# A change to a kernel

A Trainium2 kernel in Tile for eight cores. Each change is traced through the code before it is run; then its result is given, and at the end why.

## The inputs

From the reference program:

~~~python
D_MODEL = 1024
BATCH = 1
SEQ = 256
DEPTH = 2
GRID_W = 64
CTX_LEN = 256
D_MIX = D_MODEL
NA_HEADS = 8
NA_HEAD_DIM = 64
NA_WIDTH = NA_HEADS * NA_HEAD_DIM
NA_KR = 8
NA_KC = 16
DN_HEAD_DIM = 128
DN_WIDTH = D_MIX - NA_WIDTH
DN_HEADS = DN_WIDTH // DN_HEAD_DIM
DN_CONV = 5
DN_CHUNK = 64
ROPE_THETA = 10000.0
D_FF_DENSE = 2816
N_EXPERTS = 8
TOP_K = 2
D_FF_EXPERT = 3584
N_DENSE = (DEPTH + 1) // 2
N_MOE = DEPTH // 2
DEEPNORM_ALPHA = (2.0 * DEPTH) ** 0.25
DEEPNORM_BETA = (8.0 * DEPTH) ** -0.25
P_IN = 3 * NA_WIDTH + 4 * DN_WIDTH + 4 * DN_HEADS
LN_EPS = 1e-5
RMS_EPS = 1e-6
kernel_name = 'hybrid_natten_gdn_moe_diffusion_block'
_drawn_inputs = setup_float32
def setup_float32(seed: int = 0) -> dict:
    key = jax.random.key(0)
    ks = jax.random.split(key, 32)
    f32 = jnp.float32
    D = D_MODEL
    def nrm(k, shape, s):
        return jax.random.normal(k, shape, f32) * s
    dt = jnp.exp(jax.random.uniform(ks[9], (DEPTH, 2, DN_HEADS), f32, math.log(1e-3), math.log(1e-1)))
    return {
        'x': nrm(ks[0], (BATCH, SEQ, D), 1.0),
        'c': nrm(ks[1], (BATCH, D), 1.0),
        'ctx': nrm(ks[2], (BATCH, CTX_LEN, D), 1.0),
        'c_ctx': nrm(ks[3], (D,), 1.0),
        'w_mod': nrm(ks[4], (DEPTH, D, 6 * D), 0.5 * D ** -0.5),
        'b_mod': nrm(ks[5], (DEPTH, 6 * D), 0.02),
        'w_in': nrm(ks[6], (DEPTH, D, P_IN), D ** -0.5),
        'dn_conv_w': nrm(ks[7], (DEPTH, DN_CONV, 3 * DN_WIDTH), DN_CONV ** -0.5),
        'dn_a_log': jnp.log(jax.random.uniform(ks[8], (DEPTH, 2, DN_HEADS), f32, 1.0, 16.0)),
        'dn_dt_bias': dt + jnp.log(-jnp.expm1(-dt)),
        'dn_norm_g': 1.0 + nrm(ks[10], (DEPTH, DN_HEAD_DIM), 0.02),
        'na_rpb': nrm(ks[11], (DEPTH, NA_HEADS, 2 * NA_KR - 1, 2 * NA_KC - 1), 0.1),
        'na_out_g': 1.0 + nrm(ks[12], (DEPTH, NA_WIDTH), 0.02),
        'w_out': nrm(ks[13], (DEPTH, D_MIX, D), DEEPNORM_BETA * D_MIX ** -0.5),
        'ln1_g': 1.0 + nrm(ks[14], (DEPTH, D), 0.02),
        'ln1_b': nrm(ks[15], (DEPTH, D), 0.02),
        'ln2_g': 1.0 + nrm(ks[16], (DEPTH, D), 0.02),
        'ln2_b': nrm(ks[17], (DEPTH, D), 0.02),
        'ffn_w_gate': nrm(ks[18], (N_DENSE, D, D_FF_DENSE), D ** -0.5),
        'ffn_w_up': nrm(ks[19], (N_DENSE, D, D_FF_DENSE), D ** -0.5),
        'ffn_w_down': nrm(ks[20], (N_DENSE, D_FF_DENSE, D), DEEPNORM_BETA * D_FF_DENSE ** -0.5),
        'moe_router': nrm(ks[21], (N_MOE, D, N_EXPERTS), D ** -0.5),
        'moe_w_gate': nrm(ks[22], (N_MOE, N_EXPERTS, D, D_FF_EXPERT), D ** -0.5),
        'moe_w_up': nrm(ks[23], (N_MOE, N_EXPERTS, D, D_FF_EXPERT), D ** -0.5),
        'moe_w_down': nrm(ks[24], (N_MOE, N_EXPERTS, D_FF_EXPERT, D), DEEPNORM_BETA * D_FF_EXPERT ** -0.5),
    }
def setup_float32(seed=0):
    import zlib
    import numpy as np
    out = dict(_drawn_inputs(seed))
    spreads = {}
    factors = {'b_mod': 3.564, 'dn_a_log': 4.161, 'dn_norm_g': 44.786, 'na_rpb': 8.0, 'na_out_g': 26.511}
    for name, (base, spread) in spreads.items():
        noise = np.random.default_rng([zlib.crc32(name.encode()), seed]).standard_normal(out[name].shape)
        drawn = base * np.exp(spread * noise) if base else spread * noise
        out[name] = __import__('jax').numpy.asarray(drawn.astype(out[name].dtype))
    for name, factor in factors.items():
        out[name] = (out[name] * factor).astype(out[name].dtype)
    return out
def setup_inputs():
    return {k: jnp.asarray(v).astype(jnp.bfloat16) for k, v in setup_float32(0).items()}
~~~

## The kernel

This version passes the check below. Parts that the changes do not touch are left out, as marked.

~~~python
import math
from contextlib import ExitStack
import ml_dtypes
import numpy as np
import concourse.bass as bass
import concourse.tile as tile
from concourse import mybir
BF = mybir.dt.bfloat16
F32 = mybir.dt.float32
AF = mybir.ActivationFunctionType
OP = mybir.AluOpType
AX = mybir.AxisListType
RG = [list(range(8))]
C8 = ("core_a", "core_b", "hbm")
ALPHA = 4.0 ** 0.25
NEG = -1e30
DEBUG = None
def input_shard_spec():
    return {
        "w_mod": (None, None, C8),
        "b_mod": (None, C8),
        "na_rpb": (None, C8, None, None),
        "ffn_w_gate": (None, None, C8),
        "ffn_w_up": (None, None, C8),
        "ffn_w_down": (None, C8, None),
        "moe_w_gate": (None, C8, None, None),
        "moe_w_up": (None, C8, None, None),
        "moe_w_down": (None, C8, None, None),
    }
def _consts():
    i = np.arange(128)
    ident = np.eye(128)
    ones = np.ones((128, 128))
    blk = lambda b: (i[:, None] // b == i[None, :] // b).astype(np.float32)
    bd16 = blk(16)
    m16 = blk(32) - blk(16)
    m32 = blk(64) - blk(32)
    m64 = blk(128) - blk(64)
    flip = np.zeros((128, 128))
    for p in range(128):
        flip[p, (p // 64) * 64 + 63 - p % 64] = 1
    qc = 63 - (i % 64)
    cs = np.clip(qc - 8, 0, 48)
    kc = np.arange(64)
    ok = (kc[None, :] >= cs[:, None]) & (kc[None, :] < cs[:, None] + 16)
    mrev = np.tile(np.where(ok, 0.0, NEG), (1, 4))
    cb = np.concatenate([ident, ones, bd16, m16, m32, m64, flip, mrev], 1).astype(ml_dtypes.bfloat16)
    inv = 10000.0 ** (-np.arange(32) / 32.0)
    cds, cfs = [], []
    for d in range(2):
        if d == 0:
            incl = (i[None, :] >= i[:, None]).astype(np.float32)
        else:
            incl = (i[None, :] <= i[:, None]).astype(np.float32)
        strict = incl * (1 - ident)
        rc, rs_ = [], []
        for s in range(2):
            c = s if d == 0 else 1 - s
            t = c * 128 + i
            ar = (t // 64)[:, None] * inv
            ac = (t % 64)[:, None] * inv
            rc.append(np.concatenate([np.cos(ar), np.cos(ar), np.cos(ac), np.cos(ac)], 1))
            rs_.append(np.concatenate([-np.sin(ar), np.sin(ar), -np.sin(ac), np.sin(ac)], 1))
        cds.append(np.concatenate([rc[0], rc[1], rs_[0], rs_[1]], 1))
        cfs.append(np.concatenate([incl, np.where(incl > 0, 0.0, NEG), -strict], 1))
    cd = np.concatenate(cds, 0).astype(ml_dtypes.bfloat16)
    cf = np.concatenate(cfs, 0).astype(np.float32)
    cg = np.concatenate([ident, ones], 1).astype(np.float32)
    return cb, cd, cf, cg
def kernel(tc, ins, outs):
    nc = tc.nc
    es = ExitStack()
    with es:
        _body(nc, tc, ins, outs, es)
def _body(nc, tc, ins, outs, es):
    pid = nc.partition_id()
    d = pid % 2
    h = pid // 2
    V, S, G, T = nc.vector, nc.scalar, nc.gpsimd, nc.tensor
    dma = nc.sync.dma_start
    cb_np, cd_np, cf_np, cg_np = _consts()
    cb_d = nc.inline_tensor(cb_np, "c_b")
    cd_d = nc.inline_tensor(cd_np, "c_d")
    cf_d = nc.inline_tensor(cf_np, "c_f")
    cg_d = nc.inline_tensor(cg_np, "c_g")
    cp = es.enter_context(tc.sbuf_pool(name="cp", bufs=1))
    pp = es.enter_context(tc.psum_pool(name="pp", bufs=8))
    def ps(shape, dt=F32):
        return pp.tile(shape, dt, name="ps", tag="ps")
    def xchg(out, in_, **pat):
        xchgs([out[:]], [(out[:], in_[:])], **pat)
    def xchgs(shared, pairs, **pat):
        with tc.collective(replica_groups=RG, shared_outs=shared, sems=1) as cc:
            (r,) = cc.sems
            inc = 0
            for o, i in pairs:
                inc += cc.remote_dma_broadcast_einops(o, i, remote_sem=r, **pat)
            cc.wait_inc(r, inc, acquire=shared)
    wmp = [None, None]
    cv = cp.tile([128, 2, 8], BF, name="cv")
    dma(out=cv[:, 0, :], in_=ins["c_ctx"][:].rearrange("(k p) -> p k", p=128))
    dma(out=cv[:, 1, :], in_=ins["c"][0].rearrange("(k p) -> p k", p=128))
    bm = cp.tile([128, 2, 6], BF, name="bm")
    for l in range(2):
        dma(out=bm[:, l, :], in_=ins["b_mod"][l].rearrange("(m p) -> p m", p=128))
    cb = cp.tile([128, 7 * 128 + 256], BF, name="cb")
    cd = cp.tile([128, 512], BF, name="cd")
    cf = cp.tile([128, 384], F32, name="cf")
    cg = cp.tile([128, 256], F32, name="cg")
    ident = cb[:, 0:128]
    onesb = cb[:, 128:256]
    LV = [cb[:, 256 + 128 * k:384 + 128 * k] for k in range(4)]
    flip = cb[:, 768:896]
    mrev = cb[:, 896:1152]
    incl, negm, sneg = cf[:, 0:128], cf[:, 128:256], cf[:, 256:384]
    identf, onesf = cg[:, 0:128], cg[:, 128:256]
    ct = cp.tile([128, 4], F32, name="ct")
    V.memset(ct[:, 0:1], 1e-6)
    V.memset(ct[:, 1:2], 1e-5)
    V.memset(ct[:, 2:3], 4e-6)
    V.memset(ct[:, 3:4], 1.0)
    e6, e5, e46, one = (ct[:, k:k + 1] for k in range(4))
    wm = [None, None]
    def load_wmod(l, pool):
        wm[l] = pool.tile([128, 8, 768], BF, name="wm", tag="wm")
        dma(out=wm[l][:], in_=ins["w_mod"][l].rearrange("(k p) f -> p k f", p=128))
    wmx = tc.sbuf_pool(name="wmp", bufs=1)
    wmpool = wmx.__enter__()
    load_wmod(0, wmpool)
    dma(out=cb[:], in_=cb_d[:])
    mod = [cp.tile([128, 8, 12], F32, name=f"mod{l}") for l in range(2)]
    scv = cp.tile([128, 8, 2], BF, name="scv")
    th0 = cp.tile([128, 2, 8], F32, name="th0")
    S.activation(th0[:], cv[:], AF.Tanh, scale=0.5)
    V.scalar_tensor_tensor(scv[:].rearrange("p k v -> p v k"), th0[:], 1.0, cv[:], OP.add, OP.mult)
    def do_mod(l):
        p = ps([128, 6, 2])
        for m in range(6):
            for k in range(8):
                T.matmul(p[:, m, :], wm[l][:, k, m * 128:(m + 1) * 128], scv[:, k, :], start=(k == 0), stop=(k == 7))
        snd = cp.tile([128, 12], F32, name=f"msnd{l}")
        V.scalar_tensor_tensor(snd[:].rearrange("p (m v) -> p m v", v=2), p[:], 0.5,
                               bm[:, l, :].unsqueeze(2).to_broadcast([128, 6, 2]), OP.mult, OP.add)
        xchg(mod[l], snd, repeat="R p c -> S p R c")
    def mv(l, j):
        return mod[l][:].rearrange("p r (m v) -> p (r m) v", v=2)[:, 8 * j:8 * j + 8, :]
    xp = tc.sbuf_pool(name="xp", bufs=1)
    xpool = xp.__enter__()
    xn_ = xpool.tile([128, 4, 1024], BF, name="xnat")
    dma(out=xn_[:, 0:2, :], in_=ins["ctx"][0].rearrange("(t p) f -> p t f", p=128))
    dma(out=xn_[:, 2:4, :], in_=ins["x"][0].rearrange("(t p) f -> p t f", p=128))
    xo_ = xpool.tile([64, 1024], BF, name="xonat")
    dma(out=xo_[0:32, :], in_=ins["ctx"][0][bass.ds(pid * 32, 32), :])
    dma(out=xo_[32:64, :], in_=ins["x"][0][bass.ds(pid * 32, 32), :])
    dma(out=cd[:], in_=cd_d[bass.ds(d * 128, 128), :])
    dma(out=cf[:], in_=cf_d[bass.ds(d * 128, 128), :])
    dma(out=cg[:], in_=cg_d[:])
    def load_mixer_w(l, pool, opool):
        w = {}
        src = ins["w_in"][l].rearrange("(k p) f -> p k f", p=128)
        w["dn"] = pool.tile([128, 8, 384], BF, name="wdn", tag="wdn")
        for g in range(3):
            dma(out=w["dn"][:, :, g * 128:(g + 1) * 128], in_=src[:, :, bass.ds(1536 + 512 * g + h * 128, 128)])
        w["vba"] = pool.tile([128, 8, 80], BF, name="wvba", tag="wvba")
        dma(out=w["vba"][:, :, 0:64], in_=src[:, :, bass.ds(1024 + pid * 64, 64)])
        dma(out=w["vba"][:, :, 64:80], in_=src[:, :, 3584:3600])
        w["qk"] = pool.tile([128, 8, 128], BF, name="wqk", tag="wqk")
        dma(out=w["qk"][:, :, 0:64], in_=src[:, :, bass.ds(pid * 64, 64)])
        dma(out=w["qk"][:, :, 64:128], in_=src[:, :, bass.ds(512 + pid * 64, 64)])
        w["cv"] = pool.tile([128, 3, 5], BF, name="wcv", tag="wcv")
        cvs = ins["dn_conv_w"][l].rearrange("j c -> c j")
        for g in range(3):
            dma(out=w["cv"][:, g, :], in_=cvs[bass.ds(512 * g + h * 128, 128), :], allow_slow_non_contiguous=True)
        w["da"] = pool.tile([128, 2], BF, name="wda", tag="wda")
        for q, nm in enumerate(("dn_dt_bias", "dn_a_log")):
            s_ = ins[nm][l].rearrange("a b -> (a b)")[bass.ds(d * 4 + h, 1)]
            dma(out=w["da"][:, q:q + 1], in_=bass.AP(tensor=s_.tensor, offset=s_.offset, ap=[[0, 128], [1, 1]]))
        w["rp"] = pool.tile([128, 2, 256], BF, name="wrp", tag="wrp")
        rt = ins["na_rpb"]
        for qt in range(2):
            for rr in range(2):
                r = 2 * qt + rr
                off = l * 465 + (7 - r) * 31 + 15 - 63
                dma(out=w["rp"][rr * 64:(rr + 1) * 64, qt, :].rearrange("p (a b) -> p a b", a=4),
                    in_=bass.AP(tensor=rt[0].tensor, offset=off, ap=[[1, 64], [31, 4], [1, 64]]))
        w["z"] = opool.tile([128, 8, 512], BF, name="wz", tag="wz")
        dma(out=w["z"][:], in_=src[:, :, 3072:3584])
        w["wna"] = opool.tile([64, 8, 1024], BF, name="wna", tag="wna")
        dma(out=w["wna"][:], in_=ins["w_out"][l][0:512, :].rearrange("(r p) f -> p r f", p=64))
        w["wdo"] = opool.tile([128, 4, 1024], BF, name="wdo", tag="wdo")
        dma(out=w["wdo"][:], in_=ins["w_out"][l][512:1024, :].rearrange("(r p) f -> p r f", p=128))
        return w
    lw = tc.sbuf_pool(name="lw0", bufs=1)
    lwp = lw.__enter__()
    w0 = load_mixer_w(0, lwp, lwp)
    vec = {}
    for nm in ("ln1_g", "ln1_b", "ln2_g", "ln2_b"):
        vec[nm] = cp.tile([128, 2, 8], BF, name="v" + nm)
        for l in range(2):
            dma(out=vec[nm][:, l, :], in_=ins[nm][l].rearrange("(k p) -> p k", p=128), allow_slow_non_contiguous=True)
    vec["dng"] = cp.tile([128, 2], BF, name="vdng")
    dma(out=vec["dng"][:], in_=ins["dn_norm_g"][:, :].rearrange("l p -> p l"), allow_slow_non_contiguous=True)
    vec["nag"] = cp.tile([64, 2, 8], BF, name="vnag")
    for l in range(2):
        dma(out=vec["nag"][:, l, :], in_=ins["na_out_g"][l].rearrange("(r p) -> p r", p=64), allow_slow_non_contiguous=True)
    dngh = cp.tile([128, 2], F32, name="dngh")
    V.tensor_scalar(dngh[:], vec["dng"][:], 0.5, None, OP.mult)
    rtr = cp.tile([128, 8, 8], BF, name="rtr")
    dma(out=rtr[:], in_=ins["moe_router"][0].rearrange("(k p) e -> p k e", p=128))
    fw = {}
    for nm in ("gate", "up"):
        fw[nm] = lwp.tile([128, 8, 352], BF, name="f" + nm)
        dma(out=fw[nm][:], in_=ins["ffn_w_" + nm][0].rearrange("(k p) f -> p k f", p=128))
    fw["down"] = lwp.tile([128, 3, 1024], BF, name="fdown")
# ... lines 215 to 217 left out
    xT = lwp.tile([128, 8, 512], BF, name="xT", tag="xT")
    xoT = cp.tile([128, 8, 64], F32, name="xoT")
    for k in range(8):
        p = ps([128, 4, 128], BF)
        for t in range(4):
            T.transpose(p[:, t, :], xn_[:, t, k * 128:(k + 1) * 128], ident)
        (V.tensor_copy if k % 2 else S.copy)(xT[:, k, :].rearrange("p (t c) -> p t c", t=4), p[:])
    p = ps([128, 8, 64], BF)
    for k in range(8):
        T.transpose(p[:, k, :], xo_[:, k * 128:(k + 1) * 128], cb[0:64, 0:64])
    V.tensor_copy(xoT[:], p[:])
    sc1p = cp.tile([128, 8, 2], F32, name="sc1p")
    V.tensor_scalar(sc1p[:], mv(0, 1), 1.0, None, OP.add)
    hT = lwp.tile([128, 8, 512], BF, name="hT", tag="hT")
    for k in range(8):
        for v in range(2):
            V.tensor_scalar(hT[:, k, v * 256:(v + 1) * 256], xT[:, k, v * 256:(v + 1) * 256],
                            sc1p[:, k, v:v + 1], mv(0, 0)[:, k, v:v + 1], OP.mult, OP.add)
    hown = cp.tile([128, 8, 64], BF, name="hown")
    tmpo = lwp.tile([128, 8, 64], F32, name="tmpo")
    def b32(ap):
        return ap.unsqueeze(3).to_broadcast([128, 8, 2, 32])
    def v4(t):
        return t[:].rearrange("p k (v t) -> p k v t", v=2)
    V.tensor_tensor(v4(tmpo), v4(xoT), b32(sc1p[:]), OP.mult)
    V.tensor_tensor(v4(hown), v4(tmpo), b32(mv(0, 0)), OP.add)
    xp.__exit__(None, None, None) if False else None
    dbg = DEBUG or {}
    def dump(name, ap):
        if name in dbg:
            shp = list(ap.shape)
            t = nc.dram_tensor("dbg_" + name, shp, ap.dtype, kind="ExternalOutput")
            nc.sync.dma_start(out=t[tuple(slice(None) for _ in shp)], in_=ap)
    dump("mod0", mod[0][:])
    dump("hT", hT[:])
    def mixer(l, w, rhs_all, rhs_lat, lhs_tile, h_own, pool):
        nW = 64 if l == 0 else 32
        nd = lambda nm, shape, dt=BF: pool.tile(shape, dt, name=nm, tag=nm)
# ... lines 256 to 258 left out
        for q in range(15):
            V.tensor_scalar(dg[:, q, :], ident, wcf[:, q:q + 1], None, OP.mult)
        V.tensor_tensor(w["rp"][:], w["rp"][:], mrev.unsqueeze(1).to_broadcast([128, 2, 256]), OP.add)
        pad = nd("pad", [128, 3, 2, 260])
        V.memset(pad[:, :, :, 0:2], 0.0)
        V.memset(pad[:, :, :, 258:260], 0.0)
        for g in range(3):
            p = ps([128, 512])
            for k in range(8):
                T.matmul(p[:], w["dn"][:, k, g * 128:(g + 1) * 128], rhs_all(k), start=(k == 0), stop=(k == 7))
            (V.tensor_copy if g == 1 else S.copy)(pad[:, g, :, 2:258], p[:].rearrange("p (v t) -> p v t", v=2))
        pv = ps([128, 4, 80])
        for ti in range(4):
# ... lines 272 to 275 left out
        V.tensor_copy(ba[:], pv[:, :, 64:80].rearrange("p t (w e) -> p t w e", w=2))
        S.copy(vsb[:], pv[:, :, 0:64])
        u = nd("u", [128, 4, 3, 128])
        uf = u[:].rearrange("p s g c -> p (s g c)")
        for ti in range(4):
# ... lines 281 to 286 left out
            tht = pool.tile([128, 384], F32, name="tht", tag="tht", bufs=2)
            pf = p[:].rearrange("p g c -> p (g c)")
            S.activation(tht[:], pf, AF.Tanh, scale=0.5)
            off = (2 * v + c) * 384 + d * (384 * (1 - 2 * c))
            V.scalar_tensor_tensor(uf[:, bass.ds(off, 384)], tht[:], 1.0, pf, OP.add, OP.mult)
        qT = nd("qT", [64, 512])
        kT = nd("kT", [64, 512])
        p = ps([64, 512])
        for k in range(8):
            T.matmul(p[:], w["qk"][:, k, 64:128], rhs_all(k), start=(k == 0), stop=(k == 7))
        S.copy(kT[:], p[:])
        if l == 0:
            p = ps([64, 512])
            for k in range(8):
                T.matmul(p[:], w["qk"][:, k, 0:64], rhs_all(k), start=(k == 0), stop=(k == 7))
            S.mul(qT[:], p[:], 0.125)
        else:
            p = ps([64, 256])
            for k in range(8):
                T.matmul(p[:], w["qk"][:, k, 0:64], rhs_lat(k), start=(k == 0), stop=(k == 7))
            S.mul(qT[:, 256:512], p[:], 0.125)
        pz = ps([128, 4, nW])
        for m in range(4):
# ... lines 310 to 312 left out
        tz = nd("tz", [128, 4, nW], F32)
        S.activation(tz[:], pz[:], AF.Tanh, scale=0.5)
        V.scalar_tensor_tensor(gz[:], tz[:], 1.0, pz[:], OP.add, OP.mult)
        V.tensor_scalar(gz[:], gz[:], dngh[:, l:l + 1], None, OP.mult)
# ... lines 317 to 338 left out
        pg = ps([128, 2, 4])
# ... lines 340 to 349 left out
        ET = nd("ET", [128, 4, 128], F32)
# ... lines 351 to 366 left out
        C_ = cd[:, 0:256].rearrange("p (s c) -> p s c", s=2)
        S_ = cd[:, 256:512].rearrange("p (s c) -> p s c", s=2)
# ... lines 369 to 421 left out
        def mm4(*terms):
            p = ps([128, 4, 128])
            for s in range(4):
                for n, (a, b) in enumerate(terms):
                    T.matmul(p[:, s, :], a if len(a.shape) == 2 else a[:, s, :], b[:, s, :],
                             start=(n == 0), stop=(n == len(terms) - 1))
            return p
        cnt = [0]
        def ev(nm, p):
            t = pool.tile([128, 4, 128], BF, name=nm, tag=nm)
            cnt[0] += 1
            if cnt[0] % 2:
                V.tensor_copy(t[:], p[:])
            else:
                S.copy(t[:], p[:])
            return t
# ... lines 438 to 447 left out
        for q in range(3):
            X = ev("X", mm4((Nl[:, q], Tm[:])))
# ... lines 450 to 463 left out
        for s in range(4):
# ... lines 465 to 469 left out
            vn = pool.tile([128, 128], BF, name="vn", tag="vn", bufs=2)
            V.tensor_copy(vn[:], p[:])
            if s < 3:
                p2 = ps([128, 128])
                T.matmul(p2[:], nat[:, s, 5, :], vn[:], start=True, stop=True)
                Sbn = pool.tile([128, 128], BF, name="Sb", tag="Sb", bufs=2)
                Sfn = pool.tile([128, 128], F32, name="Sf", tag="Sf", bufs=2)
# ... lines 477 to 498 left out
        for v, qt in jobs:
# ... lines 500 to 506 left out
            else:
                T.matmul(p[:, 0:256], q_, kT[:, 0:256], start=True, stop=True)
                nk = 2
            mx = pool.tile([128, 1], F32, name="mx", tag="mx", bufs=2)
            V.tensor_reduce(mx[:], p[:, 0:nk * 128], AX.X, OP.max, negate=True)
            pb = pool.tile([128, 512], BF, name="pb", tag="pb", bufs=2)
            rsum = pool.tile([128, 1], F32, name="rsum", tag="rsum", bufs=2)
            S.activation(pb[:, 0:nk * 128], p[:, 0:nk * 128], AF.Exp, bias=mx[:], accum_out=rsum[:])
            V.reciprocal(rsum[:], rsum[:])
            V.tensor_scalar(pb[:, 0:nk * 128], pb[:, 0:nk * 128], rsum[:], None, OP.mult)
            pt = ps([128, 4, 128], BF)
            for q in range(nk):
                T.transpose(pt[:, q, :], pb[:, q * 128:(q + 1) * 128], ident)
            dst = PTl if v == 1 else PTc
            (S.copy if qt else V.tensor_copy)(dst[:, 0:nk, qt * 128:(qt + 1) * 128], pt[:, 0:nk, :])
        for v in ((1, 0) if l == 0 else (1,)):
            p = ps([64, 256])
# ... lines 524 to 526 left out
            vo = v * 32 if l == 0 else 0
            S.copy(nas[:, :, vo:vo + 32], p[:].rearrange("p (s t) -> p s t", s=8))
        nar = nd("nar", [64, 8, nW])
        dump(f"nas{l}", nas[:])
# ... lines 531 to 535 left out
        for r in range(8):
            T.matmul(pn[:], onesb[0:64, 0:64], sqn[:, r, :], start=(r == 0), stop=(r == 7))
        rn = nd("rn", [64, nW], F32)
        S.activation(rn[:], pn[:], AF.Ln, scale=1.0 / 512, bias=e6[0:64])
        S.activation(rn[:], rn[:], AF.Exp, scale=-0.5)
        nan = nd("nan", [64, 8, nW])
        t1 = nd("t1", [64, 8, nW], F32)
        V.tensor_tensor(t1[:], nar[:], rn[:].unsqueeze(1).to_broadcast([64, 8, nW]), OP.mult)
        V.tensor_tensor(nan[:], t1[:], vec["nag"][:, l, :].unsqueeze(2).to_broadcast([64, 8, nW]), OP.mult)
        od = nd("od", [128, 4, nW], F32)
        dr = dnr[:].rearrange("p (r e) f -> p r e f", e=2)
        V.tensor_tensor(od[:], dr[:, :, 0, :], dr[:, :, 1, :], OP.add)
        sqd = nd("sqd", [128, 4, nW])
        S.activation(sqd[:], od[:], AF.Square)
        pd = ps([128, 4, nW])
        T.matmul(pd[:], onesb, sqd[:], start=True, stop=True)
        rd = nd("rd", [128, 4, nW], F32)
        S.activation(rd[:], pd[:], AF.Ln, scale=1.0 / 128, bias=e6)
        S.activation(rd[:], rd[:], AF.Exp, scale=-0.5)
        dnn = nd("dnn", [128, 4, nW])
        V.tensor_tensor(od[:], od[:], gz[:], OP.mult)
# ... lines 557 to 559 left out
        py = ps([128, 8, nW])
        for m in range(8):
            for r in range(8):
                T.matmul(py[:, m, :], w["wna"][:, r, m * 128:(m + 1) * 128], nan[:, r, :], start=(r == 0), stop=False)
            for r in range(4):
                T.matmul(py[:, m, :], w["wdo"][:, r, m * 128:(m + 1) * 128], dnn[:, r, :], start=False, stop=(r == 3))
        return py
    def bw(ap, nW):
        return ap.unsqueeze(1).to_broadcast([128, 8, nW])
    def resid_ln(l, nW, xres, py, gate, gscale, pool):
        nv = nW // 32
        z = pool.tile([128, 8, nW], F32, name="z", tag="z")
        r4 = lambda a: a.rearrange("p k (v t) -> p k v t", v=nv)
        gb = gate.unsqueeze(3).to_broadcast([128, 8, nv, 32])
        V.tensor_tensor(r4(z[:]), r4(py[:]), gb, OP.mult)
        V.scalar_tensor_tensor(z[:], xres, ALPHA, z[:], OP.mult, OP.add)
        zs = pool.tile([128, 8, 2, nW], BF, name="zs", tag="zs")
        V.tensor_copy(zs[:, :, 0, :], z[:])
        S.activation(zs[:, :, 1, :], z[:], AF.Square)
        p = ps([128, 2, nW])
        for k in range(8):
            T.matmul(p[:], onesb, zs[:, k, :, :], start=(k == 0), stop=(k == 7))
        st = pool.tile([128, 3, nW], F32, name="st", tag="st")
        V.tensor_scalar(st[:, 0:2, :], p[:], 1.0 / 1024, None, OP.mult)
        V.tensor_tensor(st[:, 2, :], st[:, 0, :], st[:, 0, :], OP.mult)
        V.tensor_tensor(st[:, 1, :], st[:, 1, :], st[:, 2, :], OP.subtract)
        V.tensor_scalar(st[:, 1, :], st[:, 1, :], 0.0, None, OP.max)
        S.activation(st[:, 1, :], st[:, 1, :], AF.Ln, bias=e5)
        S.activation(st[:, 1, :], st[:, 1, :], AF.Exp, scale=-0.5)
        V.tensor_tensor(z[:], z[:], bw(st[:, 0, :], nW), OP.subtract)
        V.tensor_tensor(z[:], z[:], bw(st[:, 1, :], nW), OP.mult)
        return z
    def affine(out, z, ca, cbias, nW, pool, nm):
        nv = nW // 32
        r4 = lambda a: a.rearrange("p k (v t) -> p k v t", v=nv)
        if len(ca.shape) == 2:
            ca = ca.unsqueeze(2).to_broadcast([128, 8, nv])
            cbias = cbias.unsqueeze(2).to_broadcast([128, 8, nv])
            A = ca.unsqueeze(3).to_broadcast([128, 8, nv, 32]) if False else None
        t = pool.tile([128, 8, nW], F32, name="aft", tag="aft")
        V.tensor_tensor(r4(t[:]), r4(z[:]), ca.unsqueeze(3).to_broadcast([128, 8, nv, 32]), OP.mult)
        V.tensor_tensor(r4(out[:]), r4(t[:]), cbias.unsqueeze(3).to_broadcast([128, 8, nv, 32]), OP.add)
    def coefs(lm, jsh, jsc, gname, bname, lv, pool, nm):
        a = pool.tile([128, 8, 2], F32, name=nm + "a")
        b = pool.tile([128, 8, 2], F32, name=nm + "b")
        s1 = pool.tile([128, 8, 2], F32, name=nm + "s")
        V.tensor_scalar(s1[:], mv(lm, jsc), 1.0, None, OP.add)
        gv = vec[gname][:, lv, :].unsqueeze(2).to_broadcast([128, 8, 2])
        bv = vec[bname][:, lv, :].unsqueeze(2).to_broadcast([128, 8, 2])
        V.tensor_tensor(a[:], s1[:], gv, OP.mult)
        V.tensor_tensor(b[:], s1[:], bv, OP.mult)
        V.tensor_tensor(b[:], b[:], mv(lm, jsh), OP.add)
        return a, b
    def vb(nm, l, nv):
        return vec[nm][:, l, :].unsqueeze(2).to_broadcast([128, 8, nv])
    def affine_x(out, z, l, pre, nW, pool):
        nv = nW // 32
        t = pool.tile([128, 8, nW], F32, name="aft", tag="aft")
        V.tensor_tensor(t[:], z[:], vec[pre + "_g"][:, l, :].unsqueeze(2).to_broadcast([128, 8, nW]), OP.mult)
        V.tensor_tensor(out[:], t[:], vec[pre + "_b"][:, l, :].unsqueeze(2).to_broadcast([128, 8, nW]), OP.add)
    mp = tc.sbuf_pool(name="mp0", bufs=1)
    mpool = mp.__enter__()
    py = mixer(0, w0, lambda k: hT[:, k, :], None, lambda k, ti: hT[:, k, ti * 128:(ti + 1) * 128],
# ... lines 623 to 625 left out
    h2 = cp.tile([128, 8, 64], BF, name="h2")
    affine(h2, z, a1[:], b1[:], 64, mpool, "h2")
    x1 = cp.tile([128, 8, 64], F32, name="x1")
    affine_x(x1, z, 0, "ln1", 64, mpool)
    dump("x1", x1[:])
    mp.__exit__(None, None, None)
    mp = tc.sbuf_pool(name="mf0", bufs=1)
    mpool = mp.__enter__()
    hg = mpool.tile([128, 8, 8, 64], BF, name="hg")
    xchg(hg, h2, repeat="R p k f -> S p R k f")
    act = mpool.tile([128, 3, 512], BF, name="act")
    for f in range(3):
        n = 128 if f < 2 else 96
        pg = ps([128, 512]); pu = ps([128, 512])
        for k in range(8):
            T.matmul(pg[0:n, :], fw["gate"][:, k, f * 128:f * 128 + n], hg[:, :, k, :], start=(k == 0), stop=(k == 7))
        for k in range(8):
            T.matmul(pu[0:n, :], fw["up"][:, k, f * 128:f * 128 + n], hg[:, :, k, :], start=(k == 0), stop=(k == 7))
        tf = mpool.tile([128, 512], F32, name="tf", tag="tf", bufs=2)
        S.activation(tf[0:n, :], pg[0:n, :], AF.Tanh, scale=0.5)
        V.scalar_tensor_tensor(tf[0:n, :], tf[0:n, :], 1.0, pg[0:n, :], OP.add, OP.mult)
        V.tensor_tensor(act[0:n, f, :], tf[0:n, :], pu[0:n, :], OP.mult)
    fp = mpool.tile([128, 8, 8, 64], BF, name="fp")
    for m in range(8):
        p = ps([128, 512])
        for f in range(3):
            n = 128 if f < 2 else 96
            T.matmul(p[:], fw["down"][0:n, f, m * 128:(m + 1) * 128], act[0:n, f, :], start=(f == 0), stop=(f == 2))
        (V.tensor_copy if m % 2 else S.copy)(fp[:, :, m, :], p[:].rearrange("p (s t) -> p s t", s=8))
    fr = mpool.tile([128, 8, 512], BF, name="fr")
    xchg(fr, fp_flat(fp), rearrange="R p S f -> S p R f")
    pf = ps([128, 512])
    for r in range(8):
        T.matmul(pf[:], ident, fr[:, r, :], start=(r == 0), stop=(r == 7))
    load_wmod(1, wmpool)
    do_mod(1)
    g2h = mpool.tile([128, 8, 2], F32, name="g2h")
# ... lines 663 to 665 left out
    hown1 = cp.tile([128, 8, 64], BF, name="hown1")
    affine(hown1, z, a2[:], b2[:], 64, mpool, "hown1")
    x2 = cp.tile([128, 8, 64], F32, name="x2")
# ... lines 669 to 673 left out
    wmx.__exit__(None, None, None)
    wgp = es.enter_context(tc.sbuf_pool(name="wgp", bufs=1))
    mw = {}
    def mload(pool, nb, kind, q):
        t = pool.tile([128, 8, 512], BF, name=f"mw_{kind}{q}", tag="mw", bufs=nb)
        if kind == "d":
            src = ins["moe_w_down"][0, 0][512 * q:512 * q + 512, :].rearrange("(k p) f -> p k f", p=128)
            dma(out=t[:].rearrange("p a b -> p (a b)").rearrange("p (k f) -> p k f", k=4), in_=src)
        else:
            nm = "moe_w_gate" if kind == "g" else "moe_w_up"
            dma(out=t[:], in_=ins[nm][0, 0].rearrange("(k p) f -> p k f", p=128)[:, :, 512 * q:512 * q + 512])
        mw[kind, q] = t
    for kq in ("g0", "u0", "g1", "u1", "g2", "u2", "g3"):
        mload(wgp, 7, kq[0], int(kq[1]))
    m2 = tc.sbuf_pool(name="mp1", bufs=1)
    mpool = m2.__enter__()
    w1 = load_mixer_w(1, mpool, mpool)
    hT1 = mpool.tile([128, 8, 2, 8, 32], BF, name="hT1")
    ho4 = hown1[:].rearrange("p k (v t) -> p k v t", v=2)
    xchgs([hT1[:]], [(hT1[:, :, v], ho4[:, :, v]) for v in range(2)], repeat="R p k f -> S p k R f")
    hT1f = hT1[:].rearrange("p k v r t -> p k (v r t)")
    py = mixer(1, w1, lambda k: hT1f[:, k, :], lambda k: hT1f[:, k, 256:512],
               lambda k, ti: hT1f[:, k, ti * 128:(ti + 1) * 128], lambda k: hown1[:, k, 32:64], mpool)
    z = resid_ln(1, 32, x2[:, :, 32:64], py, mv(1, 2)[:, :, 1:2], 1.0, mpool)
    a1, b1 = coefs(1, 3, 4, "ln1_g", "ln1_b", 1, mpool, "cC")
    h2b = cp.tile([128, 8, 32], BF, name="h2b")
    affine(h2b, z, a1[:, :, 1:2], b1[:, :, 1:2], 32, mpool, "h2b")
    x3 = cp.tile([128, 8, 32], F32, name="x3")
    affine_x(x3, z, 1, "ln1", 32, mpool)
    dump("x3", x3[:])
    m2.__exit__(None, None, None)
    ep = es.enter_context(tc.sbuf_pool(name="ep", bufs=1))
    for kq in ("u3", "g4", "u4", "g5", "u5", "g6", "u6", "d0", "d1"):
        mload(ep, 9, kq[0], int(kq[1]))
    for q in range(2, 7):
        mload(wgp, 7, "d", q)
    wdv = lambda f, m: mw["d", f // 4][:].rearrange("p a b -> p (a b)")[:, (f % 4) * 1024 + m * 128:(f % 4) * 1024 + m * 128 + 128]
    hg2 = ep.tile([128, 8, 8, 32], BF, name="hg2")
    xchg(hg2, h2b, repeat="R p k f -> S p k R f")
    hg2f = hg2[:].rearrange("p k r t -> p k (r t)")
    pl = ps([128, 2, 8])
    for c in range(2):
        for k in range(8):
            T.matmul(pl[:, c, :], hg2f[:, k, c * 128:(c + 1) * 128], rtr[:, k, :], start=(k == 0), stop=(k == 7))
    lg = ep.tile([128, 2, 8], F32, name="lg")
    V.tensor_copy(lg[:], pl[:])
    m8 = ep.tile([128, 2, 8], F32, name="m8")
    gt = ep.tile([128, 2, 8], F32, name="gt")
    nm1 = ep.tile([128, 2], F32, name="nm1")
    sm = ep.tile([128, 2], F32, name="sm")
    for c in range(2):
        V.max(m8[:, c, :], lg[:, c, :])
        V.tensor_scalar(nm1[:, c:c + 1], m8[:, c, 0:1], -1.0, None, OP.mult)
        S.activation(gt[:, c, :], lg[:, c, :], AF.Exp, bias=nm1[:, c:c + 1])
        V.scalar_tensor_tensor(gt[:, c, :], lg[:, c, :], m8[:, c, 1:2], gt[:, c, :], OP.is_ge, OP.mult)
    V.tensor_reduce(sm[:], gt[:], AX.X, OP.add)
    V.reciprocal(sm[:], sm[:])
    gsel = ep.tile([128, 2], F32, name="gsel")
    V.tensor_tensor(gsel[:].unsqueeze(2), gt[:, :, bass.ds(pid, 1)], sm[:].unsqueeze(2), OP.mult)
    pgr = ps([128, 2, 128])
    for c in range(2):
        T.matmul(pgr[:, c, :], gsel[:, c:c + 1].to_broadcast([128, 128]), identf, start=True, stop=True)
    grow = ep.tile([128, 256], F32, name="grow")
    V.tensor_scalar(grow[:], pgr[:].rearrange("p c t -> p (c t)"), 0.5, None, OP.mult)
    mact = ep.tile([128, 28, 256], BF, name="mact")
    for f2 in range(14):
        pg = ps([128, 2, 256]); pu = ps([128, 2, 256])
        for j in range(2):
            f = 2 * f2 + j
            for k in range(8):
                T.matmul(pg[:, j, :], mw["g", f // 4][:, k, (f % 4) * 128:(f % 4) * 128 + 128], hg2f[:, k, :], start=(k == 0), stop=(k == 7))
        for j in range(2):
            f = 2 * f2 + j
            for k in range(8):
                T.matmul(pu[:, j, :], mw["u", f // 4][:, k, (f % 4) * 128:(f % 4) * 128 + 128], hg2f[:, k, :], start=(k == 0), stop=(k == 7))
        tf = ep.tile([128, 2, 256], F32, name="tf2", tag="tf2", bufs=2)
        S.activation(tf[:], pg[:], AF.Tanh, scale=0.5)
        V.scalar_tensor_tensor(tf[:], tf[:], 1.0, pg[:], OP.add, OP.mult)
        G.tensor_tensor(tf[:], tf[:], grow[:].unsqueeze(1).to_broadcast([128, 2, 256]), OP.mult)
        V.tensor_tensor(mact[:, 2 * f2:2 * f2 + 2, :], tf[:], pu[:], OP.mult)
    fp1 = ep.tile([128, 8, 8, 32], BF, name="fp1")
    for m in range(8):
        p = ps([128, 256])
        for f in range(28):
            T.matmul(p[:], wdv(f, m), mact[:, f, :], start=(f == 0), stop=(f == 27))
        (V.tensor_copy if m % 2 else S.copy)(fp1[:, :, m, :], p[:].rearrange("p (s t) -> p s t", s=8))
    fr1 = ep.tile([128, 8, 256], BF, name="fr1")
    xchg(fr1, fp_flat(fp1), rearrange="R p S f -> S p R f")
    pf = ps([128, 256])
    for r in range(8):
        T.matmul(pf[:], ident, fr1[:, r, :], start=(r == 0), stop=(r == 7))
    z = resid_ln(1, 32, x3[:], _re(pf, 32), mv(1, 5)[:, :, 1:2], 1.0, ep)
    xo = ep.tile([128, 8, 32], F32, name="xo")
    affine_x(xo, z, 1, "ln2", 32, ep)
    pt = [ps([32, 4, 128]) for _ in range(2)]
    for k in range(8):
        T.transpose(pt[k // 4][:, k % 4, :], xo[:, k, :], identf)
    on = ep.tile([32, 1024], BF, name="on")
    for q in range(2):
        (V.tensor_copy if q else S.copy)(on[:, q * 512:(q + 1) * 512], pt[q][:].rearrange("p a b -> p (a b)"))
    og = ep.tile([32, 8, 1024], BF, name="og")
    xchg(og, on, repeat="R p f -> S p R f")
    dma(out=outs[0][0].rearrange("(r p) f -> p r f", p=32), in_=og[:])
class _View:
    def __init__(self, ap):
        self.ap = ap
    def __getitem__(self, k):
        return self.ap
def fp_flat(t):
    return _View(t[:].rearrange("p s k t -> p s (k t)"))
def _re(pf, n):
    return _View(pf[:].rearrange("p (k t) -> p k t", t=n))
~~~

## The check

Each version is built for the chip and then run in the instruction-level simulator with its race detector on. The run must end, and the outputs must be finite and agree with the reference within bounds. A version can fail by a data race, a semaphore race, a deadlock, NaN or inf, wrong values, a read of memory that it has not written, or a refusal by the build. The simulator fills memory that was never written with NaN and refuses most reads of bytes that still belong to an earlier tile. Tile gives a tile its slot at its first write; tiles of one tag take their slots in the order in which the code first writes them, while other ready work may be reordered; a deadlock over slots is found when the kernel is built.

## Change 1, to the kernel above

~~~diff
--- before.py
+++ after.py
@@ -44,7 +44,9 @@
     kc = np.arange(64)
     ok = (kc[None, :] >= cs[:, None]) & (kc[None, :] < cs[:, None] + 16)
     mrev = np.tile(np.where(ok, 0.0, NEG), (1, 4))
-    cb = np.concatenate([ident, ones, bd16, m16, m32, m64, flip, mrev], 1).astype(ml_dtypes.bfloat16)
+    low = (i[:, None] < i[None, :]).astype(np.float32)
+    iota = np.tile(np.arange(256)[None, :], (128, 1))
+    cb = np.concatenate([ident, ones, bd16, m16, m32, m64, flip, mrev, low, iota], 1).astype(ml_dtypes.bfloat16)
     inv = 10000.0 ** (-np.arange(32) / 32.0)
     cds, cfs = [], []
     for d in range(2):
@@ -103,7 +105,7 @@
     bm = cp.tile([128, 2, 6], BF, name="bm")
     for l in range(2):
         dma(out=bm[:, l, :], in_=ins["b_mod"][l].rearrange("(m p) -> p m", p=128))
-    cb = cp.tile([128, 7 * 128 + 256], BF, name="cb")
+    cb = cp.tile([128, 1536], BF, name="cb")
     cd = cp.tile([128, 512], BF, name="cd")
     cf = cp.tile([128, 384], F32, name="cf")
     cg = cp.tile([128, 256], F32, name="cg")
@@ -112,6 +114,7 @@
     LV = [cb[:, 256 + 128 * k:384 + 128 * k] for k in range(4)]
     flip = cb[:, 768:896]
     mrev = cb[:, 896:1152]
+    low, iota = cb[:, 1152:1280], cb[:, 1280:1536]
     incl, negm, sneg = cf[:, 0:128], cf[:, 128:256], cf[:, 256:384]
     identf, onesf = cg[:, 0:128], cg[:, 128:256]
     ct = cp.tile([128, 4], F32, name="ct")
@@ -711,6 +714,12 @@
     hg2 = ep.tile([128, 8, 8, 32], BF, name="hg2")
     xchg(hg2, h2b, repeat="R p k f -> S p k R f")
     hg2f = hg2[:].rearrange("p k r t -> p k (r t)")
+    hn = ep.tile([128, 2, 8, 128], BF, name="hn")
+    for c in range(2):
+        p = ps([128, 8, 128], BF)
+        for k in range(8):
+            T.transpose(p[:, k, :], hg2f[:, k, c * 128:(c + 1) * 128], ident)
+        (S.copy if c else V.tensor_copy)(hn[:, c], p[:])
     pl = ps([128, 2, 8])
     for c in range(2):
         for k in range(8):
@@ -718,45 +727,110 @@
     lg = ep.tile([128, 2, 8], F32, name="lg")
     V.tensor_copy(lg[:], pl[:])
     m8 = ep.tile([128, 2, 8], F32, name="m8")
-    gt = ep.tile([128, 2, 8], F32, name="gt")
-    nm1 = ep.tile([128, 2], F32, name="nm1")
-    sm = ep.tile([128, 2], F32, name="sm")
     for c in range(2):
         V.max(m8[:, c, :], lg[:, c, :])
-        V.tensor_scalar(nm1[:, c:c + 1], m8[:, c, 0:1], -1.0, None, OP.mult)
-        S.activation(gt[:, c, :], lg[:, c, :], AF.Exp, bias=nm1[:, c:c + 1])
-        V.scalar_tensor_tensor(gt[:, c, :], lg[:, c, :], m8[:, c, 1:2], gt[:, c, :], OP.is_ge, OP.mult)
-    V.tensor_reduce(sm[:], gt[:], AX.X, OP.add)
-    V.reciprocal(sm[:], sm[:])
+    sel = ep.tile([128, 2], BF, name="sel")
+    V.tensor_tensor(sel[:].unsqueeze(2), lg[:, :, bass.ds(pid, 1)], m8[:, :, 1:2], OP.is_ge)
+    self_ = ep.tile([128, 2], F32, name="self")
+    V.tensor_copy(self_[:], sel[:])
+    pp_ = ps([128, 3])
+    T.matmul(pp_[:, 0:1], low, sel[:, 0:1], start=True, stop=True)
+    T.matmul(pp_[:, 1:2], low, sel[:, 1:2], start=True, stop=False)
+    T.matmul(pp_[:, 1:2], onesb, sel[:, 0:1], start=False, stop=True)
+    T.matmul(pp_[:, 2:3], onesb, sel[:, 0:1], start=True, stop=False)
+    T.matmul(pp_[:, 2:3], onesb, sel[:, 1:2], start=False, stop=True)
+    cnt = ep.tile([128, 1], mybir.dt.int32, name="cnt")
+    V.tensor_scalar(cnt[:], pp_[:, 2:3], 64.0, None, OP.max)
+    pos = ep.tile([128, 2], F32, name="pos")
+    V.tensor_copy(pos[:], pp_[:, 0:2])
+    Pm = ep.tile([128, 2, 256], BF, name="Pm")
+    for c in range(2):
+        V.tensor_scalar(Pm[:, c, :], iota, pos[:, c:c + 1], self_[:, c:c + 1], OP.is_equal, OP.mult)
+    ET_ = mybir.EngineType
+    wreg = nc.values_load(cnt[0:1, 0:1], engines=[ET_.PE, ET_.Activation, ET_.DVE], min_val=64, max_val=256)
+    rT = T.shape_register(0)
+    T.move_shape([rT], [[(1, wreg)]])
+    rS, rV = S.shape_register(0), V.shape_register(0)
+    S.move_shape([rS], [[(1, wreg), (256, 2)]])
+    V.move_shape([rV], [[(1, wreg), (256, 2)]])
+    hs = ep.tile([128, 8, 256], BF, name="hs")
+    for k2 in range(4):
+        p = ps([128, 2, 256])
+        for j in range(2):
+            for c in range(2):
+                T.matmul(p[:, j, :].shape_from_register(rT), hn[:, c, 2 * k2 + j, :], Pm[:, c, :].shape_from_register(rT),
+                         start=(c == 0), stop=(c == 1))
+        if k2 % 2:
+            V.tensor_copy(hs[:, 2 * k2:2 * k2 + 2, :].shape_from_register(rV), p[:].shape_from_register(rV))
+        else:
+            S.activation(hs[:, 2 * k2:2 * k2 + 2, :].shape_from_register(rS), p[:].shape_from_register(rS), AF.Copy)
+    df = ep.tile([128, 2, 2], F32, name="df")
+    V.tensor_tensor(df[:, :, 0:1], m8[:, :, 1:2], m8[:, :, 0:1], OP.subtract)
+    V.tensor_tensor(df[:, :, 1:2], lg[:, :, bass.ds(pid, 1)], m8[:, :, 0:1], OP.subtract)
+    S.activation(df[:], df[:], AF.Exp)
+    V.tensor_scalar(df[:, :, 0], df[:, :, 0], 1.0, None, OP.add)
+    V.reciprocal(df[:, :, 0], df[:, :, 0])
     gsel = ep.tile([128, 2], F32, name="gsel")
-    V.tensor_tensor(gsel[:].unsqueeze(2), gt[:, :, bass.ds(pid, 1)], sm[:].unsqueeze(2), OP.mult)
-    pgr = ps([128, 2, 128])
-    for c in range(2):
-        T.matmul(pgr[:, c, :], gsel[:, c:c + 1].to_broadcast([128, 128]), identf, start=True, stop=True)
-    grow = ep.tile([128, 256], F32, name="grow")
-    V.tensor_scalar(grow[:], pgr[:].rearrange("p c t -> p (c t)"), 0.5, None, OP.mult)
+    V.tensor_tensor(gsel[:], df[:, :, 0], df[:, :, 1], OP.mult)
+    gh = ep.tile([128, 2, 2], BF, name="gh")
+    V.tensor_copy(gh[:, :, 0], gsel[:])
+    V.tensor_tensor(gh[:, :, 1], gsel[:], gh[:, :, 0], OP.subtract)
+    pq = ps([128, 2, 2])
+    for b_ in range(2):
+        for c in range(2):
+            T.matmul(pq[:, b_, :], Pm[:, c, b_ * 128:(b_ + 1) * 128], gh[:, c, :], start=(c == 0), stop=(c == 1))
+    gsl = ep.tile([128, 2], F32, name="gsl")
+    V.tensor_reduce(gsl[:], pq[:], AX.X, OP.add)
+    ppt = ps([128, 2, 2, 128], BF)
+    for b_ in range(2):
+        for c in range(2):
+            T.transpose(ppt[:, b_, c, :], Pm[:, c, b_ * 128:(b_ + 1) * 128], ident)
+    PT = ep.tile([128, 2, 256], BF, name="PT")
+    S.copy(PT[:], ppt[:].rearrange("p b c t -> p b (c t)"))
     mact = ep.tile([128, 28, 256], BF, name="mact")
+    sls = [ep.tile([128, 2, 256], F32, name=f"sl{i}") for i in range(2)]
+    uls = [ep.tile([128, 2, 256], F32, name=f"ul{i}") for i in range(2)]
+    yT = ep.tile([128, 8, 256], BF, name="yT")
+    for t in sls + uls + [yT]:
+        G.memset(t[:], 0.0)
     for f2 in range(14):
         pg = ps([128, 2, 256]); pu = ps([128, 2, 256])
+        for kind, p in (("g", pg), ("u", pu)):
+            for j in range(2):
+                f = 2 * f2 + j
+                for k in range(8):
+                    T.matmul(p[:, j, :].shape_from_register(rT), mw[kind, f // 4][:, k, (f % 4) * 128:(f % 4) * 128 + 128],
+                             hs[:, k, :].shape_from_register(rT), start=(k == 0), stop=(k == 7))
+        sl, ul = sls[f2 % 2], uls[f2 % 2]
+        S.activation(sl[:].shape_from_register(rS), pg[:].shape_from_register(rS), AF.Silu)
+        V.tensor_copy(ul[:].shape_from_register(rV), pu[:].shape_from_register(rV))
+        V.tensor_tensor(mact[:, 2 * f2:2 * f2 + 2, :], sl[:], ul[:], OP.mult)
+    for m2 in range(4):
+        p = ps([128, 2, 256])
         for j in range(2):
-            f = 2 * f2 + j
-            for k in range(8):
-                T.matmul(pg[:, j, :], mw["g", f // 4][:, k, (f % 4) * 128:(f % 4) * 128 + 128], hg2f[:, k, :], start=(k == 0), stop=(k == 7))
-        for j in range(2):
-            f = 2 * f2 + j
-            for k in range(8):
-                T.matmul(pu[:, j, :], mw["u", f // 4][:, k, (f % 4) * 128:(f % 4) * 128 + 128], hg2f[:, k, :], start=(k == 0), stop=(k == 7))
-        tf = ep.tile([128, 2, 256], F32, name="tf2", tag="tf2", bufs=2)
-        S.activation(tf[:], pg[:], AF.Tanh, scale=0.5)
-        V.scalar_tensor_tensor(tf[:], tf[:], 1.0, pg[:], OP.add, OP.mult)
-        G.tensor_tensor(tf[:], tf[:], grow[:].unsqueeze(1).to_broadcast([128, 2, 256]), OP.mult)
-        V.tensor_tensor(mact[:, 2 * f2:2 * f2 + 2, :], tf[:], pu[:], OP.mult)
+            for f in range(28):
+                T.matmul(p[:, j, :].shape_from_register(rT), wdv(f, 2 * m2 + j), mact[:, f, :].shape_from_register(rT),
+                         start=(f == 0), stop=(f == 27))
+        V.tensor_copy(yT[:, 2 * m2:2 * m2 + 2, :].shape_from_register(rV), p[:].shape_from_register(rV))
     fp1 = ep.tile([128, 8, 8, 32], BF, name="fp1")
-    for m in range(8):
-        p = ps([128, 256])
-        for f in range(28):
-            T.matmul(p[:], wdv(f, m), mact[:, f, :], start=(f == 0), stop=(f == 27))
-        (V.tensor_copy if m % 2 else S.copy)(fp1[:, :, m, :], p[:].rearrange("p (s t) -> p s t", s=8))
+    yn = ep.tile([128, 2, 8, 128], BF, name="yn")
+    for m4 in range(2):
+        p = ps([128, 2, 4, 128], BF)
+        for b_ in range(2):
+            for j in range(4):
+                T.transpose(p[:, b_, j, :], yT[:, 4 * m4 + j, b_ * 128:(b_ + 1) * 128], ident)
+        for b_ in range(2):
+            if b_:
+                V.tensor_scalar(yn[:, b_, 4 * m4:4 * m4 + 4, :], p[:, b_], gsl[:, b_:b_ + 1], None, OP.mult)
+            else:
+                S.mul(yn[:, b_, 4 * m4:4 * m4 + 4, :], p[:, b_], gsl[:, b_:b_ + 1])
+        for j2 in range(2):
+            p = ps([128, 2, 256])
+            for j in range(2):
+                m = 4 * m4 + 2 * j2 + j
+                for b_ in range(2):
+                    T.matmul(p[:, j, :], yn[:, b_, m, :], PT[:, b_, :], start=(b_ == 0), stop=(b_ == 1))
+                (V.tensor_copy if j else S.copy)(fp1[:, :, m, :], p[:, j, :].rearrange("p (s t) -> p s t", s=8))
     fr1 = ep.tile([128, 8, 256], BF, name="fr1")
     xchg(fr1, fp_flat(fp1), rearrange="R p S f -> S p R f")
     pf = ps([128, 256])
~~~

### Trace

1. The hunks, in order.
- `_consts`: `cb` gains `low` (128 columns) and `iota` (256 columns).
- `cb` tile: `[128, 1152]` becomes `[128, 1536]` BF; views `low` = 1152:1280 and `iota` = 1280:1536.
- After `hg2f`: tile `hn`, two PSUM tiles `[128,8,128]` BF.
- Router: `gt`, `nm1`, `sm` and `grow` go; `sel`, `self_`, `pp_`, `cnt`, `pos`, `Pm` come, with a count register `wreg` and shape registers `rT`, `rS`, `rV`.
- `hs` gathers tokens; `df`, `gsel`, `gh`, `pq`, `gsl` hold the gates; `ppt` and `PT` hold the transposed selection.
- Expert loop: `tf2` goes; `sls`, `uls`, `yT` come, with register shapes and `AF.Silu`.
- Output: `yn` and a scatter matmul into `fp1`.

2. Are the constants fully loaded? Columns: 7·128 = 896, plus 256 = 1152, plus 128 = 1280, plus 256 = 1536. The existing `dma(out=cb[:], in_=cb_d[:])` fills the whole tile, and BF represents 0..255 exactly. This closes.

3. `hn`: `[128,8,128]` BF is 2048 bytes, one bank. For c=0, k=0..7, each transpose writes its own columns and nothing accumulates. The copy fills `hn[:, c]`; c=1 fills the second half. Every byte is written before `hs` reads it.

4. The prefix sum: `low[k,m]` is 1 for k<m, so `T.matmul(pp_[:, 0:1], low, sel[:, 0:1]...)` gives the exclusive count for token m. Column 1 adds the total of half 0; column 2 is the total of both. Does `start=True` on a later column harm an earlier one in this bank? The Trainium skill's PSUM page says it clears the bits over the bank but not the data. Each group ends before the next starts on the in-order PE, so columns 0 and 1 keep their sums.

5. `pos` and `self_` are both F32, and two pointer scalars in one instruction must have the same dtype. For a selected token at position 5, `Pm[token, c, 5]` is 1; an unselected row is multiplied by 0. Core `pid` compares its own logit with the second maximum, as the old `is_ge` did. All 512 columns of `Pm` are written.

6. The register: `cnt` is `max(total, 64)`, at most 256, integer in fp32 and then int32. `values_load` feeds PE, Activation and DVE, the three engines that call `move_shape`. `rT` is `(1, wreg)`; `rS` and `rV` are `(1, wreg), (256, 2)`, matching the 256-column rows of `hs`, `sl`, `ul`, `yT` and the PSUM tiles. The largest access is 2 × 256 fp32, 2048 bytes, one bank.

7. Are unwritten tails read? With wreg = 70, `hs` has columns 0..69 per row; its only reader is `hs[:, k, :].shape_from_register(rT)`. `pg` and `pu` are read through `rS` and `rV`, the written columns only. `V.tensor_tensor(mact..., sl[:], ul[:], OP.mult)` reads all 256 columns, and `G.memset(t[:], 0.0)` wrote the tails of all four tiles. `yT` is memset too, so its full transposes read zeros. At f2=0, 1 and 13 the slots are 0, 1 and 1; wreg is constant, so the tails stay zero. The NaN suspicion is closed by the memset line.

8. Gates: the old value is exp(l−m0)/(1+exp(m1−m0)) for a selected expert. `df[:, :, 0]` becomes the reciprocal of that denominator and `df[:, :, 1]` the numerator. `gh` splits the product into high and low BF parts, and `gsl` sums them per slot. The old 0.5 belonged to the tanh form; `AF.Silu` needs none. `S.mul` and `V.tensor_scalar` apply `gsl[:, b_:b_ + 1]` on the slot partitions.

9. Scatter: `ppt[:, b_, c]` is slot by token, `PT[:, b_]` runs over 256 tokens, and contraction over slots for b_=0,1 gives features by tokens. `fp1[:, :, m, :]` receives m = 4·m4 + 2·j2 + j, that is 0..7. Rebinding `p` inside the j2 loop comes after both reads of the transposed `p` in program order. `G` touches only SBUF. The removed `G.tensor_tensor` took its own dependencies with it; no hand-written wait was removed. The local names `cnt` and `m2` replace nothing used later.

10. Space remains: does the last phase fit in a partition? `wgp` holds 7 × 8192 = 57344 bytes and stays open to the end. `ep` has bufs=1, with one slot per distinct name.
- Kept: `mw` 9 × 8192 = 73728, `hg2` 4096, `mact` 14336, `fp1` 4096, `fr1` 4096.
- Tail: z 1024, zs 1024, st 384, aft 1024, xo 1024, on 2048, og 8·1024·2 = 16384; sum 22912.
- New: `hn` 4096, `Pm` 1024, `hs` 4096, `PT` 1024, `sls` 4096, `uls` 4096, `yT` 4096, `yn` 4096; sum 26624.
`ep` is 100352 + 22912 + 26624 = 149888. With `wgp`: 207232.

11. `cp` also stays open. Printed large tiles: `cb` 3072, `cd` 1024, `cf` 1536, `cg` 1024, `mod` 768, `xoT` 2048, `hown` 1024, `h2` 1024, `x1` 2048, `hown1` 1024, `x2` 2048, `h2b` 512, `x3` 1024: 18176. Total 225408 before the small tiles. The Trainium skill's SBUF page gives about 208 KiB usable of 224 KiB after the DMA-descriptor scratch: 212992 bytes. The excess is about 12.4 KB.

12. Does the same count admit the old kernel? Removing 26624 and the 768 bytes of `cb`, and adding `tf2` 4096 and `grow` 1024, gives 203136, under 212992. So the limit and the sum agree with the passing version. This assumes that the unprinted lines around 669 close `lw0` and `xp`; any pool still open would only raise the total. The one doubt is whether the builder really withholds the 16 KiB: against 229376 bytes the new total would fit by under 4 KB.

13. The dataflow closes everywhere, the riskiest access being the full-width read of `sl` and `ul`, covered by the memsets. The space sum is the only fault found, and it would be met before any instruction runs. The forecast is a refusal by the build for lack of SBUF, with the reserve as the remaining doubt.

Verdict before the run: the build refuses it (chance of passing: 27 in 100).

### Result

The version was refused by the build.

~~~text
ValueError: Not enough space for pool "ep" with 146.75 kb per partition, max_allocated=0 in MemoryType.SB. There was 133.375 kb per partition left
Pool allocated at kernel.py:799
~~~

## Trying a fix

Steps 10 to 12 found it. The 146.75 kb (150272 bytes) is step 10's 149888 plus 384 for small tiles; 133.375 kb is what `ep` may take. A repair must free 13696 bytes; `mact`, dead before `og` is written, frees 14336 by sharing one slot.

~~~diff
--- before.py
+++ after.py
@@ -788,5 +788,5 @@
     PT = ep.tile([128, 2, 256], BF, name="PT")
     S.copy(PT[:], ppt[:].rearrange("p b c t -> p b (c t)"))
-    mact = ep.tile([128, 28, 256], BF, name="mact")
+    mact = ep.tile([128, 28, 256], BF, name="mact", tag="mact_og")
     sls = [ep.tile([128, 2, 256], F32, name=f"sl{i}") for i in range(2)]
     uls = [ep.tile([128, 2, 256], F32, name=f"ul{i}") for i in range(2)]
@@ -846,5 +846,5 @@
     for q in range(2):
         (V.tensor_copy if q else S.copy)(on[:, q * 512:(q + 1) * 512], pt[q][:].rearrange("p a b -> p (a b)"))
-    og = ep.tile([32, 8, 1024], BF, name="og")
+    og = ep.tile([32, 8, 1024], BF, name="og", tag="mact_og")
     xchg(og, on, repeat="R p f -> S p R f")
     dma(out=outs[0][0].rearrange("(r p) f -> p r f", p=32), in_=og[:])
~~~

One slot of 16384 bytes replaces 14336 plus 16384, so `ep` needs 135936 bytes, 132.75 kb, and 640 bytes remain. The last reads of `mact` feed `yT`, long before `og`, so the slot closes no cycle. The new risk is that peers write `og`: its exchange must wait for this core's release of `mact`. The larger risk is a second fault behind the refusal, in the register shapes, the count register or `AF.Silu`. Chance of passing: 66 in 100.

The patched version passed the check.

The pass confirms that `ep` fits once `mact` and `og` share a slot, and that nothing behind the refusal fails the check; it says nothing of a chip, where the patched version was not run. The patch cures the fault and keeps the whole change. It gives up little: peers' writes to `og` wait for the last reads of `mact`, which `on` already follows. Sharing slots among `hn`, `yT`, `hs`, `yn` and other short-lived tiles is another place; those four alone would free at most 8192 of the 13696 bytes, because `hn` and `hs` are in use together.

## Why change 1 failed

A pool is granted only what the open pools leave in each partition. The message shows that rule, and the Trainium skill's SBUF page gives the usable size behind it. With `bufs=1`, tiles of different tags in one pool never share bytes unless placed with `offset=`, however far apart their uses lie. Before the change nothing but the smaller sum of `ep` protected these lines: its weight tiles and `og` were already there, and fitted.

On a chip. The build refuses this version, so no program exists and nothing reaches a chip.

The trace in hindsight. Steps 10 to 12 decided it, and they hold. The shortfall of step 11, which the step took before the small tiles, is 13696 bytes in the message. The doubt in step 12, whether the 16 KiB is withheld, is settled by the message: at 229376 bytes the space left would put 35456 in pools other than `wgp` and `ep`, against 18176 counted. At about 212,800 it puts about 18,900 there, which leaves about 700 for small tiles of `cp`. That agrees with the step's assumption, resting on left-out lines, that `lw0` and `xp` are closed.

To carry over. When a change adds tiles to a pool, add up its slots in bytes per partition (for each tag its largest tile times its `bufs`), with the pools still open, against 208 KiB rather than 224 KiB.
